# A change to a kernel

A Trainium2 kernel in raw Bass. Each change is traced through the code before it is run; then its result is given, and at the end why.

## The inputs

From the reference program:

~~~python
D_MODEL = 2048
BATCH = 1
SEQ = 256
DEPTH = 1
DEC_BATCH = 8
DEC_SEQ = 1
PAST_LEN = 256
PAGE_SIZE = 128
MIX_WIDTH = D_MODEL
ATT_WIDTH = MIX_WIDTH // 2
CONV_WIDTH = MIX_WIDTH - ATT_WIDTH
V_DIM = 128
N_ATT_HEADS = ATT_WIDTH // V_DIM
QK_HALF = V_DIM // 2
QK_DIM = 2 * QK_HALF
CONV_K = 3
N_GROUPS = 4
EXPERTS_PER_GROUP = 8
N_EXPERTS = N_GROUPS * EXPERTS_PER_GROUP
TOP_K = 2
D_EXPERT = D_MODEL // 4
MOE_BLOCK = 128
Q_BLOCK = 128
EPS = 1e-6
IN_COLS = 3 * ATT_WIDTH + 3 * CONV_WIDTH
kernel_name = "hybrid_diffattn_shortconv_hiermoe_step"
_drawn_inputs = setup_inputs
def setup_inputs(seed: int = 0) -> dict:
    key = jax.random.key(seed)
    ks = jax.random.split(key, 26)
    f32 = jnp.float32
    def nrm(k, shape, scale):
        return jax.random.normal(k, shape, f32) * scale
    n_pages = PAST_LEN // PAGE_SIZE
    n_used = DEC_BATCH * n_pages
    n_pool = n_used + max(1, n_used // 4)
    page_table = jax.random.permutation(ks[5], n_pool)[:n_used].reshape(DEC_BATCH, n_pages).astype(jnp.int32)
    return {
        "x_prompt": nrm(ks[0], (BATCH, SEQ, D_MODEL), 1.0),
        "x_sample": nrm(ks[1], (DEC_BATCH, DEC_SEQ, D_MODEL), 1.0),
        "cache_k": nrm(ks[2], (DEPTH, n_pool, PAGE_SIZE, N_ATT_HEADS, QK_DIM), 1.0),
        "cache_v": nrm(ks[3], (DEPTH, n_pool, PAGE_SIZE, N_ATT_HEADS, V_DIM), 1.0),
        "state_conv": nrm(ks[4], (DEPTH, DEC_BATCH, CONV_K - 1, CONV_WIDTH), 1.0),
        "page_table": page_table,
        "norm_mix": 1.0 + nrm(ks[6], (DEPTH, D_MODEL), 0.02),
        "w_in": nrm(ks[7], (DEPTH, D_MODEL, IN_COLS), D_MODEL ** -0.5),
        "g_q": 1.0 + nrm(ks[8], (DEPTH, QK_HALF), 0.02),
        "g_k": 1.0 + nrm(ks[9], (DEPTH, QK_HALF), 0.02),
        "lam_q1": nrm(ks[10], (DEPTH, QK_HALF), 0.1),
        "lam_k1": nrm(ks[11], (DEPTH, QK_HALF), 0.1),
        "lam_q2": nrm(ks[12], (DEPTH, QK_HALF), 0.1),
        "lam_k2": nrm(ks[13], (DEPTH, QK_HALF), 0.1),
        "g_sub": 1.0 + nrm(ks[14], (DEPTH, V_DIM), 0.02),
        "conv_w": nrm(ks[15], (DEPTH, CONV_K, CONV_WIDTH), CONV_K ** -0.5),
        "w_out": nrm(ks[16], (DEPTH, MIX_WIDTH, D_MODEL), MIX_WIDTH ** -0.5),
        "norm_ffn": 1.0 + nrm(ks[17], (DEPTH, D_MODEL), 0.02),
        "w_router_group": nrm(ks[18], (DEPTH, D_MODEL, N_GROUPS), D_MODEL ** -0.5),
        "b_router_group": nrm(ks[19], (DEPTH, N_GROUPS), 0.01),
        "w_router_expert": nrm(ks[20], (DEPTH, D_MODEL, N_EXPERTS), D_MODEL ** -0.5),
        "b_router_expert": nrm(ks[21], (DEPTH, N_EXPERTS), 0.01),
        "w_gate": nrm(ks[22], (DEPTH, N_EXPERTS, D_MODEL, D_EXPERT), D_MODEL ** -0.5),
        "w_up": nrm(ks[23], (DEPTH, N_EXPERTS, D_MODEL, D_EXPERT), D_MODEL ** -0.5),
        "w_down": nrm(ks[24], (DEPTH, N_EXPERTS, D_EXPERT, D_MODEL), D_EXPERT ** -0.5),
    }
def setup_inputs(seed=0):
    import zlib
    import numpy as np
    out = dict(_drawn_inputs(seed))
    spreads = {}
    factors = {'g_q': 3.228,
     'lam_q1': 5.193,
     'g_sub': 8.403,
     'b_router_group': 4.504,
     'b_router_expert': 26.83,
     'norm_ffn': 4.018}
    for name, (base, spread) in spreads.items():
        noise = np.random.default_rng([zlib.crc32(name.encode()), seed]).standard_normal(out[name].shape)
        drawn = base * np.exp(spread * noise) if base else spread * noise
        out[name] = __import__('jax').numpy.asarray(drawn.astype(out[name].dtype))
    for name, factor in factors.items():
        out[name] = (out[name] * factor).astype(out[name].dtype)
    return out
~~~

## The kernel

This version passes the check below. Parts that the changes do not touch are left out, as marked.

~~~python
from contextlib import ExitStack
import concourse.bass as bass
from concourse import mybir
F32 = mybir.dt.float32
I32 = mybir.dt.int32
ALU = mybir.AluOpType
ACT = mybir.ActivationFunctionType
AX = mybir.AxisListType
P = 128
D = 2048
KT = D // P
SEQ = 256
NB = 8
T = SEQ + NB
TT = 3
H = 8
HD = 128
HALF = HD // 2
ATT = H * HD
# ... lines 20 to 26 left out
NE = GROUPS * EPG
F = D // 4
FC = F // P
# ... lines 30 to 32 left out
SLOTS = 8
UNIT = 4096
UC = UNIT // KT
TPU = UC // P
EG = 4
C = P // EG
NG = NE // EG
PASS_SLOTS = NE * C
MAXPASS = -(-T // C)
UPE = 6
UPG = UPE * EG
RG = 8
RE = RG + NE
FRONT = ([("q", u) for u in range(4)] + [("k", u) for u in range(4)] + [("v", u) for u in range(4)]
# ... lines 47 to 51 left out
NFRONT = len(FRONT)
COLUMN = {"q": 0, "k": ATT, "v": 2 * ATT, "B": 3 * ATT, "C": 3 * ATT + CONV, "X": 3 * ATT + 2 * CONV}
TILES = ([("q", h) for h in range(H)] + [("k", h) for h in range(H)] + [("v", h) for h in range(H)]
# ... lines 55 to 63 left out
PPU = 4
CONSTS = [("ident", P), ("ones", P), ("eps", 1), ("slope", 1), ("neg_c1", 1), ("c0", 1), ("kth", MAXPASS), ("token", NB),
          ("fold", C), ("blk", P), ("sel", H * NB), ("dist", SEQ), ("kpos", PAST)]
CONST_AT, _n = {}, 0
for _name, _w in CONSTS:
    CONST_AT[_name] = (_n, _n + _w)
# ... lines 70 to 82 stand in the diff
for _s in STEPS:
    _n += 1 if _s[0] == 2 else 4
    ADDS_BY[_s] = _n
# ... lines 86 to 94 stand in the diff
X0_BANKS = (3, 4, 5, 6)
X1_BANKS = (0, 1, 2, 3)
class Steps:
    def __init__(self, eng, sem):
        self.eng, self.sem, self.n, self.base = eng, sem, 0, 0
# ... lines 100 to 107 left out
def build(nc, ins, outs):
    ctx = ExitStack()
    with ctx:
        def sb(name, shape, dt=F32):
            return ctx.enter_context(nc.sbuf_tensor(name, shape, dt))
        def sem(name):
            return ctx.enter_context(nc.semaphore(name))
        ring = sb("ring", [P, SLOTS, UNIT])
        xa = sb("xa", [P, TT, D])
        bc = sb("bc", [P, 2 * KT * T])
# ... lines 118 to 125 left out
        bank = [ctx.enter_context(nc.psum_tensor(f"bank{i}", [P, 512], F32)) for i in range(8)]
        def const(name):
            a, b = CONST_AT[name]
            return consts[:, a:b]
# ... lines 130 to 133 left out
        ident = const("ident")
# ... lines 135 to 171 left out
        nmax = piece(4)
# ... lines 173 to 193 left out
        y0 = KT * T
        sqy = [bc[:, y0 + T * i:y0 + T * i + T] for i in range(2)]
        sacc = bc[:, y0 + 2 * T:y0 + 3 * T]
        h2s = bc[0:NB, y0:y0 + D]
        sel = bc[:, y0 + 2048:y0 + 2432].rearrange("p (t s) -> p t s", t=TT)
        gate = bc[:, y0 + 2432:y0 + 2816].rearrange("p (t s) -> p t s", t=TT)
        gateT = bc[:, y0 + 2816:y0 + 3200].rearrange("p (t s) -> p t s", t=TT)
        g_sb = bc[:, y0 + 3200:y0 + 3712]
        u_sb = bc[:, y0 + 3712:y0 + 4224]
        wrv = bc[:, y0 + 2816:y0 + 2816 + KT * RE].rearrange("p (k e) -> p k e", k=KT)
        rbias = bc[:, y0 + 3460:y0 + 3460 + RE]
        logA = bc[64:64 + RE, y0 + 3500:y0 + 3500 + T]
        logitsT = bc[64:64 + RE, y0 + 3764:y0 + 3764 + T]
        outrows = bc[:, y0 + 4030:y0 + 4158]
# ... lines 208 to 214 stand in the diff
        actT = catf[:, 2 * D:2 * D + P].rearrange("p (c s) -> p c s", c=FC)
        scratch = tmp[:, 2560:4096]
# ... lines 217 to 241 left out
        slot_full = [sem(f"slot_full{i}") for i in range(SLOTS)]
# ... lines 243 to 253 left out
        x2_zero = sem("x2_zero")
# ... lines 255 to 299 left out
        o_ready = sem("o_ready")
# ... lines 301 to 313 left out
        y_T = sem("y_T")
        sums2 = sem("sums2")
        rms_ready = sem("rms_ready")
        h2_ready = sem("h2_ready")
        xa_ready = sem("xa_ready")
# ... lines 319 to 331 left out
        gate_ready = sem("gate_ready")
        gathered = sem("gathered")
        xrow_copied = sem("xrow_copied")
        xe_T = sem("xe_T")
        xe_ready = sem("xe_ready")
        gate_T = sem("gate_T")
        gateT_copied = sem("gateT_copied")
        g_done = sem("g_done")
        u_done = sem("u_done")
        g_copied = sem("g_copied")
        u_copied = sem("u_copied")
        folded = sem("folded")
        silu_done = sem("silu_done")
        hidden_ready = sem("hidden_ready")
        hidden_T = sem("hidden_T")
        act_ready = sem("act_ready")
        unit_used = sem("unit_used")
        half_used = sem("half_used")
        half_in = sem("half_in")
        end_in = sem("end_in")
        down_half = sem("down_half")
        down_done = sem("down_done")
        ye_copied = sem("ye_copied")
        mixed = sem("mixed")
        mix_added = sem("mix_added")
# ... lines 357 to 362 stand in the diff
        act_step = sem("act_step")
        def slot_of(n):
            return n % SLOTS
        front_total = [0] * SLOTS
# ... lines 367 to 373 left out
        def used_wait(eng, n):
            kind, u = FRONT[n]
            if kind == "KP":
                eng.wait_ge(page_sum, PPU * (u + 1))
            elif kind == "QB":
                eng.wait_ge(page_mul, 8 * (u + 1))
            elif kind == "VP":
                eng.wait_ge(s_pv, u + 1)
            else:
                eng.wait_ge(tile_done, TILE_AT[(kind, TPU * u + TPU - 1)] + 1)
        block = ctx.enter_context(nc.Block())
        @block.sync
        def _(sp):
# ... lines 387 to 391 left out
            for n, (kind, u) in enumerate(FRONT):
# ... lines 393 to 413 left out
                elif kind in ("KP", "VP"):
# ... lines 415 to 417 left out
                    for i in range(PPU):
                        j = u * PPU + i
                        page = sp.value_load(pages[0:1, j:j + 1], min_val=0, max_val=pool_rows.shape[0] - 1)
                        sp.dma_start(ring[:, s, i * ATT:(i + 1) * ATT],
                                     pool_rows[bass.ds(page, 1), :, :].rearrange("o s c -> s (o c)")
                                     ).then_inc(slot_full[s], 16)
                else:
                    c0 = COLUMN[kind] + u * UC
                    sp.dma_start(ring[:, s, :].rearrange("p (k c) -> p k c", k=KT),
                                 w_in[:, :, c0:c0 + UC]).then_inc(slot_full[s], 16)
# ... lines 428 to 467 stand in the diff
            sp.wait_ge(routed, 1)
            npass = sp.value_load(npass_sb[0:1, 0:1], min_val=1, max_val=MAXPASS)
            with sp.If(npass > 1):
                pairs(NG - 1, NG - 1)
                with sp.Fori(1, npass) as r:
                    with sp.Fori(0, NG) as g:
# ... lines 474 to 486 stand in the diff
            every = npass * (NG * NADDS)
            last = EG - 1
            def added(step, n):
                sp.wait_ge(mix_added, every + (ADDS_BY[step] + n))
            for n in range(4):
                added((0, last), n - 3)
                cols = slice(512 * n, 512 * n + 512)
# ... lines 494 to 503 left out
        def _(pe):
# ... lines 505 to 702 left out
            def keep_busy(n):
                for _ in range(n):
                    pe.matmul(bank[7][:, 0:P], ident, ident, start=True, stop=True)
# ... lines 706 to 729 left out
            def gather(j, it):
                if j == 0:
                    pe.wait_ge(sel_ready, it + 5)
                elif j == 1:
                    pe.wait_ge(sel_ready, it + 4)
                    pe.wait_ge(mix_added, it * NADDS + NADDS)
                for t in range(TT):
                    for c in range(4):
                        cols = slice(c * 512, (c + 1) * 512)
                        if t < 2:
                            lhs, rhs = sel[:, t, j * C:(j + 1) * C], h2[:, t, cols]
                        else:
# ... lines 742 to 904 stand in the diff
            act.dma_start(consts[:, 0:NFIRST], ins["consts"][:, 0:NFIRST]).then_inc(consts_in, 16)
            act.wait_ge(zeroed, 1)
            A(nmax[:, 1:2], nmax[:, 0:1], ACT.Sqrt)
# ... lines 908 to 1069 left out
            for at in Y_ORDER:
                if at is None:
                    continue
                t, g = at
                act.wait_ge(y_T, n_turned + 1)
                n = P if t < 2 else NB
                to = (h2[:, t, :] if t < 2 else h2s).rearrange("p (c m q) -> p m c q", c=4, m=4)[:, :, :, 32 * g:32 * g + 32]
# ... lines 1077 to 1088 stand in the diff
            A(gex, gex, ACT.Exp).then_inc(gexed, 1)
            A(ew, ew, ACT.Exp).then_inc(gexed, 1)
            act.wait_ge(x2_zero, 1)
# ... lines 1092 to 1122 stand in the diff
                act.wait_ge(row_moved, npass * (NG * 4) + (n + 1))
                act.dma_start(y[1][:, cols], xa[:, 1, cols]).then_inc(y_stored, 16)
        @block.vector
        def _(dve):
# ... lines 1127 to 1257 left out
                V.tensor_scalar(selfsel, const("sel"), rowsc[:, PAST:PAST + 1], None, ALU.mult).then_inc(s_probs, 1)
# ... lines 1259 to 1395 left out
            def select(a, b, each):
                for t in range(TT):
                    st.add(V.tensor_scalar(second[t][:, a:b], iota[:, a:b], pos2[:, t:t + 1], None, ALU.is_equal))
                    st.do(V.tensor_scalar(sel[:, t, a:b], iota[:, a:b], pos1[:, t:t + 1], srstd[:, t:t + 1], ALU.is_equal, ALU.mult))
                    ins_ = V.scalar_tensor_tensor(sel[:, t, a:b], second[t][:, a:b], srstd[:, t:t + 1], sel[:, t, a:b],
                                                  ALU.mult, ALU.add)
                    if each or t == TT - 1:
                        ins_.then_inc(sel_ready, 1)
                    else:
                        st.add(ins_)
# ... lines 1406 to 1412 stand in the diff
                dve.wait_ge(xe_T, half + 1)
                part = slice(2 * half, 2 * half + 2)
                V.tensor_tensor(xeT[0].rearrange("p (m c) s -> p m c s", m=4)[:, part],
                                bank[(5, 7)[half]][:, :].rearrange("p (m c s) -> p m c s", m=4, c=4)[:, part],
                                gffn.rearrange("p (m c) -> p m c", c=4).unsqueeze(3).to_broadcast([P, 4, 4, C])[:, part], ALU.mult
                                ).then_inc(xe_ready, 1)
            select(0, C, True)
            st.do(V.tensor_reduce(cmax, bank[3][:, TT * NE:(TT + 1) * NE], AX.X, ALU.max))
            st.do(V.tensor_scalar(cwork, const("kth"), cmax, None, ALU.is_lt))
            st.do(V.tensor_reduce(cpass, cwork, AX.X, ALU.add))
            V.memset(esum[:, 0:1], 0.0).then_inc(mix_added, NADDS)
            V.memset(esum[:, 1:2], 0.0).then_inc(mixed, NSTEPS)
# ... lines 1425 to 1432 stand in the diff
            st.do(V.tensor_tensor(w_n, w_n, gs, ALU.mult))
            st.do(V.reciprocal(w1.unsqueeze(2), w_n))
            st.do(V.tensor_tensor(w2.unsqueeze(2), w1.unsqueeze(2), ew, ALU.mult))
            dve.wait_ge(routed, 1)
            npass = dve.value_load(npass_sb[0:1, 0:1], min_val=1, max_val=MAXPASS)
            before = st.n
            with dve.Fori(0, npass) as r:
                with dve.Fori(0, NG) as g:
                    it = r * NG + g
# ... lines 1442 to 1454 left out
                    def mix_adds(step):
                        t, j = step
                        to = MIX_BANKS[step]
                        dve.wait_ge(mixed, it * NSTEPS + (NSTEPS + STEP_AT[step] + 1))
                        if t == 2:
                            V.tensor_tensor(xa[:, 2, 0:512], xa[:, 2, 0:512], bank[to[0]][:, :], ALU.add).then_inc(mix_added, 1)
                            return
                        for n in range(4):
                            cols = slice(n * 512, (n + 1) * 512)
# ... lines 1464 to 1486 stand in the diff
        @block.gpsimd
        def _(pool):
            G = nc.gpsimd
            G.memset(nmax[:, 0:1], 0.0).then_inc(zeroed, 1)
            G.memset(cold, 0.0).then_inc(cold_zero, 1)
# ... lines 1492 to 1520 left out
            pool.wait_ge(wr_in, 64)
            G.tensor_tensor(wrv, wrv, gffnT.unsqueeze(2).to_broadcast([P, KT, RE]), ALU.mult).then_inc(wr_ready, 1)
# ... lines 1523 to 1533 stand in the diff
LOOP_STEPS = (2 * TT - 1) + 1 + (3 * TT - 1)
def _constants():
# ... lines 1536 to 1543 left out
    put("fold", np.tile(np.eye(C), (EG, 1)))
    put("blk", np.kron(np.eye(2), np.ones((HALF, HALF))) / HALF)
    put("sel", np.tile(np.eye(H * NB), (2, 1)))
# ... lines 1547 to 1578 left out
~~~

## The check

Each version is built for the chip and then run in the instruction-level simulator with its race detector on. The run must end, and the outputs must be finite and agree with the reference within bounds. A version can fail by a data race, a semaphore race, a deadlock, NaN or inf, wrong values, a read of memory that it has not written, or a refusal by the build. The simulator fills memory that was never written with NaN and refuses most reads of bytes that still belong to an earlier tile. The race detector takes semaphore waits and drains, with what follows from them, as order. Queue order serves between TensorE's matmuls and transposes, except in the row-tile case below; on another engine it does not order a compute instruction's write after an earlier compute instruction's read, whatever the distance. It also counts as data races, when nothing orders them, two engines on one PSUM bank and 32-partition quadrant, reads included; two matmuls from different row tiles of one tiling mode into one bank and quadrant; and two Pool instructions in which different Q7 cores both read or both write the same 16 partitions, the cores being counted from each operand's start partition. A wait on an engine's compute instruction covers its earlier compute instructions. Most reads of SBUF or PSUM bytes last written under another tensor's name are refused, padding included.

## Change 1, to the kernel above

~~~diff
--- before.py
+++ after.py
@@ -70,13 +70,18 @@
     _n += _w
 NCONST = _n
 NFIRST = CONST_AT["fold"][0]
+LOADS = [("g", 0), ("u", 0), ("g", 1), ("u", 1), ("d", 0), ("g", 2), ("u", 2), ("d", 1), ("g", 3), ("u", 3), ("d", 2), ("d", 3)]
+LOAD_AT = {b: 2 * n for n, b in enumerate(LOADS)}
+FIRST_LOADS = (10, 11, 9, 12, 13, 14, 15)
+FIRST_SLOT = {**{m: m for m in range(SLOTS)}, 10: 0, 11: 2, 9: 1, 12: 3, 13: 4, 14: 5, 15: 6, **{m: m - 16 for m in range(16, UPG)}}
+FIRST_BEFORE = {10: 0, 11: 2, 9: 1, 12: 3, 13: 4, 14: 5, 15: 6, 16: 10, 17: 9, 18: 11, 19: 12, 20: 13, 21: 14, 22: 15, 23: 7}
 LATE = [("iota", P), ("tri", P), ("group", NE), ("pad", 512 - 2 * P - NE)]
 LATE_AT, _n = {}, 0
 for _name, _w in LATE:
     LATE_AT[_name] = (_n, _n + _w)
     _n += _w
 SLOPES = [2.0 ** (-8.0 * (h + 1) / H) for h in range(H)]
-STEPS = [(t, j) for j in range(EG - 1) for t in (0, 2, 1)] + [(0, EG - 1), (2, EG - 1)]
+STEPS = [(t, j) for j in range(EG - 2) for t in (0, 2, 1)] + [(t, j) for j in (EG - 2, EG - 1) for t in (0, 2)]
 NSTEPS = len(STEPS)
 STEP_AT = {s: n for n, s in enumerate(STEPS)}
 ADDS_BY, _n = {}, 0
@@ -86,9 +91,12 @@
 NADDS = _n
 MIX_BANKS = {s: (4, 5, 6, 7) for s in STEPS}
 MIX_BANKS.update({(2, j): (2,) for j in range(EG)})
+MIX_BANKS[(0, EG - 2)] = (2, 5, 6, 7)
+MIX_BANKS[(2, EG - 2)] = (5,)
 MIX_BANKS[(0, EG - 1)] = (5, 6, 7, 2)
 MIX_BANKS[(2, EG - 1)] = (5,)
 ROW_BANKS = (0, 1, 3, 4)
+GATE_BANK = (5, 5, 5, 6)
 Y_ORDER = [(0, g) for g in range(4)] + [(1, g) for g in range(4)] + [(2, 0), (2, 1), None, (2, 2), (2, 3)]
 Y_BANKS = (4, 1, 2, 0)
 NY = 12
@@ -208,7 +216,9 @@
         xeT = [bc[:, 512 * i:512 * i + 512].rearrange("p (k s) -> p k s", k=KT) for i in range(2)]
         ye = bc[:, 1024:1536]
         xrow = bc[:, 1536:2048]
-        hidden = bc[C:2 * C, 2048:2560]
+        hidden = bc[C:2 * C, y0:y0 + 512]
+        spare = xa[:, 0:2, :].rearrange("p a n -> p (a n)")
+        spare_half = bc[:, 2048:2048 + UNIT // 2]
         second = [late("tri"), late("pad")[:, 0:P], const("blk")]
         catf = cat[:, :, :].rearrange("p k t -> p (k t)")
         h2 = catf[:, 0:2 * D].rearrange("p (t d) -> p t d", t=2)
@@ -357,6 +367,9 @@
         row_mixed = sem("row_mixed")
         row_moved = sem("row_moved")
         xs_moved = sem("xs_moved")
+        spare_in = sem("spare_in")
+        spare_half_in = sem("spare_half_in")
+        x0_ready = sem("x0_ready")
         y_stored = sem("y_stored")
         state_stored = sem("state_stored")
         dve_step = sem("dve_step")
@@ -428,40 +441,55 @@
             wg = ins["w_gate"].rearrange("l (g j) (p k) f -> (l g) p j (k f)", j=EG, k=KT)
             wu = ins["w_up"].rearrange("l (g j) (p k) f -> (l g) p j (k f)", j=EG, k=KT)
             wd = ins["w_down"].rearrange("l (g j) (p k) d -> (l g) p j (k d)", j=EG, k=FC)
-            def stream_unit(g, j, i, s):
-                half = i % 2
-                src = (wg, wu, wd)[i // 2][bass.ds(g, 1), :, j, half * UNIT:(half + 1) * UNIT].rearrange("o p n -> p (o n)")
-                sp.dma_start(ring[:, s, :], src).then_inc(slot_full[s], 16)
+            def source(g, m):
+                kind, j = LOADS[m // 2]
+                src = {"g": wg, "u": wu, "d": wd}[kind][bass.ds(g, 1), :, j, (m % 2) * UNIT:(m % 2 + 1) * UNIT]
+                return src.rearrange("o p n -> p (o n)")
+            def stream_unit(g, m, s):
+                sp.dma_start(ring[:, s, :], source(g, m)).then_inc(slot_full[s], 16)
             def expert_used(m, it):
-                j, i = divmod(m, UPE)
-                if i in (0, 2):
-                    sp.wait_ge(unit_used, it * (2 * EG) + (2 * j + i // 2 + 1))
+                (kind, j), i = LOADS[m // 2 % len(LOADS)], m % 2
+                if i == 0 and kind != "d":
+                    sp.wait_ge(unit_used, it * (2 * EG) + (2 * j + (1 if kind == "g" else 2)))
                 else:
-                    sp.wait_ge({1: g_done, 3: u_done, 4: down_half, 5: down_done}[i], it * EG + (j + 1))
+                    done = {"g": g_done, "u": u_done, "d": (down_half, down_done)[i]}[kind]
+                    sp.wait_ge(done, it * EG + (j + 1))
             def pairs(g, it):
-                for m in range(UPG // 2):
-                    j, b = divmod(m, UPE // 2)
-                    s = slot_of(NFRONT + 2 * m)
-                    expert_used(2 * m + 1 - SLOTS, it)
-                    src = (wg, wu, wd)[b][bass.ds(g, 1), :, j, :].rearrange("o p n -> p (o n)")
+                for n in range(UPG // 2):
+                    kind, j = LOADS[n]
+                    s = slot_of(NFRONT + 2 * n)
+                    if 2 * n < SLOTS:
+                        expert_used(2 * n + 1 - SLOTS + UPG, it - 1)
+                    else:
+                        expert_used(2 * n + 1 - SLOTS, it)
+                    src = {"g": wg, "u": wu, "d": wd}[kind][bass.ds(g, 1), :, j, :].rearrange("o p n -> p (o n)")
                     sp.dma_start(ring[:, s:s + 2, :].rearrange("p a n -> p (a n)"), src).then_inc(slot_full[s], 16)
                     sp.sem_inc(slot_full[s + 1], 16)
                 sp.sem_inc(end_in, 16)
-            for m in range(UPG):
-                s = slot_of(NFRONT + m)
-                j, i = divmod(m, UPE)
-                if m < SLOTS:
-                    used_wait(sp, NFRONT + m - SLOTS)
-                elif m == SLOTS:
+            for m in range(SLOTS):
+                if m == 2:
+                    sp.wait_ge(o_ready, H + 1)
+                    sp.dma_start(spare, source(0, SLOTS)).then_inc(spare_in, 16)
+                used_wait(sp, NFRONT + m - SLOTS)
+                stream_unit(0, m, slot_of(NFRONT + m))
+            sp.wait_ge(y_T, NY)
+            sp.dma_start(spare_half, source(0, SLOTS + 1)[:, 0:UNIT // 2]).then_inc(spare_half_in, 16)
+            for m in FIRST_LOADS + tuple(range(16, UPG)):
+                s = slot_of(NFRONT + FIRST_SLOT[m])
+                if m == 10:
                     sp.wait_ge(half_used, 1)
-                    src = wu[0, :, j, 0:UNIT]
+                    src = source(0, m)
                     sp.dma_start(ring[:, s, 0:UNIT // 2], src[:, 0:UNIT // 2]).then_inc(half_in, 16)
-                    expert_used(0, 0)
+                    expert_used(FIRST_BEFORE[m], 0)
                     sp.dma_start(ring[:, s, UNIT // 2:], src[:, UNIT // 2:]).then_inc(slot_full[s], 16)
                     continue
-                else:
-                    expert_used(m - SLOTS, 0)
-                stream_unit(0, j, i, s)
+                if m == UPG - 1:
+                    sp.sem_inc(slot_full[s], 16)
+                expert_used(FIRST_BEFORE[m], 0)
+                if m == SLOTS + 1:
+                    sp.dma_start(ring[:, s, 0:UNIT // 2], source(0, m)[:, UNIT // 2:]).then_inc(slot_full[s], 16)
+                    continue
+                stream_unit(0, m, s)
             sp.sem_inc(end_in, 16)
             with sp.Fori(1, NG - 1) as g:
                 pairs(g, g)
@@ -474,13 +502,15 @@
                         pairs(g, r * NG + g)
             with sp.Else():
                 for m in range(UPG):
-                    j, i = divmod(m, UPE)
                     s = slot_of(NFRONT + m)
-                    expert_used(m - SLOTS, NG - 1)
+                    if m < SLOTS:
+                        expert_used(m - SLOTS + UPG, NG - 2)
+                    else:
+                        expert_used(m - SLOTS, NG - 1)
                     if m < UPG - 1:
-                        stream_unit(NG - 1, j, i, s)
+                        stream_unit(NG - 1, m, s)
                         continue
-                    src = wd[NG - 1, :, j, UNIT:2 * UNIT]
+                    src = source(NG - 1, m)
                     sp.dma_start(ring[:, s, 0:UNIT // 2], src[:, 0:UNIT // 2]).then_inc(slot_full[s], 16)
                     sp.dma_start(ring[:, s, UNIT // 2:], src[:, UNIT // 2:]).then_inc(end_in, 16)
             y = outs["y_prompt"].rearrange("o (t p) d -> (o t) p d", p=P)
@@ -742,163 +772,200 @@
                             lhs, rhs = sel[0:NB, t, j * C:(j + 1) * C], h2s[:, cols]
                         m = pe.matmul(bank[4][c * C:(c + 1) * C, :], lhs, rhs, start=t == 0, stop=t == TT - 1, skip_group_check=True)
                 m.then_inc(gathered, 1)
-            def turn_rows(e, parts=range(4)):
-                if parts[0] == 0:
-                    pe.wait_ge(xrow_copied, e + 1)
-                for m_ in parts:
-                    m = pe.transpose(bank[5][:, m_ * P:(m_ + 1) * P], xrow[:, m_ * P:(m_ + 1) * P], ident)
-                if parts[-1] == 3:
-                    m.then_inc(xe_T, 1)
-            def first_rows(half):
-                for t in range(TT):
+            def turn_rows(e):
+                pe.wait_ge(xrow_copied, e)
+                for m_ in range(4):
+                    m = pe.transpose(bank[7][:, m_ * P:(m_ + 1) * P], xrow[:, m_ * P:(m_ + 1) * P], ident)
+                m.then_inc(xe_T, 1)
+            def first_columns(half, tiles):
+                for t in tiles:
                     if half == 0:
                         pe.wait_ge(sel_ready, t + 1)
-                        if t == 0:
-                            pe.wait_ge(h2_ready, 9)
+                        pe.wait_ge(h2_ready, (4, 8, NY)[t])
+                    for k in range(8 * half, 8 * half + 8):
+                        m_, c = divmod(k, 4)
+                        block = slice(c * 512 + m_ * P, c * 512 + m_ * P + P)
+                        if t < 2:
+                            lhs, rhs = h2[:, t, block], sel[:, t, 0:C]
+                        else:
+                            lhs, rhs = h2s[:, block], sel[0:NB, t, 0:C]
+                        m = pe.matmul(bank[(5, 7)[half]][:, k * C:(k + 1) * C], lhs, rhs, start=t == 0, stop=t == TT - 1,
+                                      skip_group_check=True)
+                if tiles[-1] == TT - 1:
+                    m.then_inc(xe_T, 1)
+            keep_busy(12)
+            first_columns(0, (0, 1, 2))
+            first_columns(1, (0,))
+            def experts(it, first):
+                def weights(kind, j, i):
+                    m = LOAD_AT[(kind, j)] + i
+                    s = slot_of(NFRONT + (FIRST_SLOT[m] if first else m))
+                    if first:
+                        before = sum(FIRST_SLOT.get(x) == FIRST_SLOT[m] for x in range(m + 1))
+                        if m == UPG - 1:
+                            before += 1
+                        pe.wait_ge(slot_full[s], front_total[s] + 16 * before)
+                        if m == 10:
+                            pe.wait_ge(half_in, 16)
+                        return ring[:, s, :]
+                    before = sum(slot_of(NFRONT + x) == s for x in range(m + 1))
+                    for at in (slot_of(NFRONT + m - i), s)[:1 + i]:
+                        pe.wait_ge(slot_full[at], it * (16 * UPG // SLOTS) + (front_total[at] + 16 * before))
+                    return ring[:, s, :]
+                def unit_products(j, kind, i):
+                    b = 0 if kind == "g" else 1
+                    w = weights(kind, j, i).rearrange("p (k f) -> p k f", f=F)
+                    for x in range(8):
+                        k, c = 8 * i + x, x % 4
+                        m = pe.matmul(bank[b][c * C:(c + 1) * C, :], xeT[j % 2][:, k, :], w[:, x, :],
+                                      start=i == 0 and x < 4, stop=i == 1 and x >= 4, skip_group_check=True)
+                        if first and (j, kind, i, x) == (0, "g", 0, 3):
+                            m.then_inc(half_used, 1)
+                    m.then_inc((unit_used, (g_done, u_done)[b])[i], 1)
+                def fold(e):
+                    pe.wait_ge(g_copied, e + 1)
+                    pe.wait_ge(u_copied, e + 1)
+                    pe.matmul(bank[3][0:C, :], const("fold"), g_sb, start=True, stop=True, skip_group_check=True)
+                    pe.matmul(bank[3][C:2 * C, :], const("fold"), u_sb, start=True, stop=True, skip_group_check=True
+                              ).then_inc(folded, 1)
+                def turn_hidden(e):
+                    for c in range(FC):
+                        m = pe.transpose(bank[3][:, c * C:(c + 1) * C], hidden[:, c::FC], ident[C:2 * C, C:2 * C])
+                    m.then_inc(hidden_T, 1)
+                def down(j, i):
+                    if first and (j, i) == (0, 0):
+                        pe.wait_ge(spare_in, 16)
+                        w = spare.rearrange("p (c d) -> p c d", c=FC // 2)
+                    elif first and (j, i) == (0, 1):
+                        pe.wait_ge(spare_half_in, 16)
+                        w = weights("d", j, i)
+                    else:
+                        w = weights("d", j, i).rearrange("p (c d) -> p c d", c=FC // 2)
+                    for c in range(FC // 2):
+                        if (j, i, c) == (EG - 1, 1, 1):
+                            pe.wait_ge(end_in, it * 16 + 16)
+                        if first and (j, i) == (0, 1):
+                            wc = (spare_half, w[:, 0:UNIT // 2])[c]
+                        else:
+                            wc = w[:, c, :]
+                        for n in range(4):
+                            m = pe.matmul(bank[2][n * C:(n + 1) * C, :], actT[:, i * FC // 2 + c, :], wc[:, n * 512:(n + 1) * 512],
+                                          start=i == 0 and c == 0, stop=i == 1 and c == FC // 2 - 1, skip_group_check=True)
+                    m.then_inc((down_half, down_done)[i], 1)
+                def adds_done(step, n=0):
+                    pe.wait_ge(mix_added, it * NADDS + (NADDS + ADDS_BY[step] + n))
+                def mix(step):
+                    t, j = step
+                    to = MIX_BANKS[step]
+                    for n in range(4):
+                        rows_ = slice(n * C, (n + 1) * C)
                         if t == 2:
-                            pe.wait_ge(h2_ready, NY)
-                    for c in range(4):
-                        cols = slice(c * 512 + half * 256, c * 512 + half * 256 + 256)
-                        if t < 2:
-                            lhs, rhs = sel[:, t, 0:C], h2[:, t, cols]
+                            m = pe.matmul(bank[to[0]][rows_, :], gateT[rows_, 2, 0:C], ye[rows_, :],
+                                          start=True, stop=True, skip_group_check=True)
+                            continue
+                        m = pe.matmul(bank[to[n]][:, :], gateT[rows_, t, :], ye[rows_, :], start=True, stop=True)
+                    m.then_inc(mixed, 1)
+                def turn_gate(j):
+                    to = bank[GATE_BANK[j]]
+                    for t in range(TT):
+                        for c in range(4):
+                            m = pe.matmul(to[c * C:(c + 1) * C, t * P:(t + 1) * P], gate[:, t, j * C:(j + 1) * C], ident,
+                                          start=True, stop=True, skip_group_check=True)
+                    m.then_inc(gate_T, 1)
+                def residual(n):
+                    pe.matmul(bank[ROW_BANKS[n]][:, :], ident, xa[:, 1, n * 512:(n + 1) * 512], start=True, stop=False)
+                def mix_row(j, n):
+                    rows_ = slice(n * C, (n + 1) * C)
+                    m = pe.matmul(bank[ROW_BANKS[n]][:, :], gateT[rows_, 1, :], ye[rows_, :], start=False, stop=j == EG - 1)
+                    if j == EG - 1:
+                        m.then_inc(row_mixed, 1)
+                def next_rows(j):
+                    if j == 0:
+                        pe.wait_ge(mix_added, it * NADDS + NADDS)
+                        pe.wait_ge(row_moved, it * 4 + 4)
+                    gather((j + 1) % EG, it)
+                for j in range(EG):
+                    e = it * EG + j
+                    pe.wait_ge(xe_ready, 2 * e + 1)
+                    if j == 0:
+                        pe.wait_ge(row_moved, it * 4 + 2)
+                        unit_products(j, "g", 0)
+                        if first:
+                            first_columns(1, (1, 2))
+                        unit_products(j, "u", 0)
+                        pe.wait_ge(xe_ready, 2 * e + 2)
+                        unit_products(j, "g", 1)
+                        unit_products(j, "u", 1)
+                        next_rows(j)
+                    else:
+                        pe.wait_ge(xe_ready, 2 * e + 2)
+                        unit_products(j, "g", 0)
+                        if j == 1:
+                            pe.wait_ge(hidden_ready, e)
                         else:
-                            lhs, rhs = sel[0:NB, t, 0:C], h2s[:, cols]
-                        m = pe.matmul(bank[(4, 6)[half]][c * C:(c + 1) * C, 0:256], lhs, rhs, start=t == 0, stop=t == TT - 1,
-                                      skip_group_check=True)
-                m.then_inc(gathered, 1)
-            first_rows(0)
-            first_rows(1)
+                            pe.wait_ge(ye_copied, e - 1)
+                            pe.wait_ge(gateT_copied, e - 1)
+                            mix((0, j - 2))
+                            mix((2, j - 2))
+                        unit_products(j, "g", 1)
+                        if j == 1:
+                            turn_hidden(e - 1)
+                        if j >= 2:
+                            adds_done((0, j - 2))
+                            mix((1, j - 2))
+                            adds_done((1, j - 2), -3)
+                        next_rows(j)
+                        unit_products(j, "u", 0)
+                        if j >= 2:
+                            adds_done((1, j - 2))
+                            turn_gate(j - 1)
+                        unit_products(j, "u", 1)
+                        pe.wait_ge(act_ready, e)
+                    fold(e)
+                    turn_rows(e + 1)
+                    if j == 0:
+                        pe.wait_ge(gate_ready, it + 1)
+                        turn_gate(j)
+                        continue
+                    if j == EG - 1:
+                        residual(0)
+                        residual(1)
+                        residual(3)
+                    if j >= 2:
+                        adds_done((2, j - 2))
+                    down(j - 1, 0)
+                    pe.wait_ge(hidden_ready, e + 1)
+                    down(j - 1, 1)
+                    turn_hidden(e)
+                e = it * EG + EG - 1
+                pe.wait_ge(ye_copied, e)
+                pe.wait_ge(gateT_copied, e)
+                for n in (0, 1, 3):
+                    mix_row(EG - 2, n)
+                pe.wait_ge(xe_ready, 2 * e + 4)
+                mix((0, EG - 2))
+                pe.wait_ge(act_ready, e + 1)
+                residual(2)
+                adds_done((0, EG - 2), -1)
+                mix_row(EG - 2, 2)
+                mix((2, EG - 2))
+                turn_gate(EG - 1)
+                down(EG - 1, 0)
+                down(EG - 1, 1)
+                pe.wait_ge(ye_copied, e + 1)
+                pe.wait_ge(gateT_copied, e + 1)
+                adds_done((2, EG - 2))
+                mix((0, EG - 1))
+                for n in range(4):
+                    if n == 3:
+                        adds_done((0, EG - 1), -3)
+                    mix_row(EG - 1, n)
+                mix((2, EG - 1))
+            experts(0, True)
             pe.wait_ge(routed, 1)
             npass = pe.value_load(npass_sb[0:1, 0:1], min_val=1, max_val=MAXPASS)
-            for half in range(2):
-                pe.wait_ge(xrow_copied, half + 1)
-                for m_ in (2 * half, 2 * half + 1):
-                    m = pe.transpose(bank[(5, 7)[half]][:, m_ * P:(m_ + 1) * P], xrow[:, m_ * P:(m_ + 1) * P], ident)
-                m.then_inc(xe_T, 1)
-            with pe.Fori(0, npass) as r:
-                with pe.Fori(0, NG) as g:
-                    it = r * NG + g
-                    def weights(j, i):
-                        m = j * UPE + i
-                        s = slot_of(NFRONT + m)
-                        before = sum(slot_of(NFRONT + x) == s for x in range(m + 1))
-                        for at in (slot_of(NFRONT + m - i % 2), s)[:1 + i % 2]:
-                            pe.wait_ge(slot_full[at], it * (16 * UPG // SLOTS) + (front_total[at] + 16 * before))
-                        if m == SLOTS:
-                            pe.wait_ge(half_in, 16)
-                        return ring[:, s, :]
-                    def unit_products(j, b, i):
-                        w = weights(j, 2 * b + i).rearrange("p (k f) -> p k f", f=F)
-                        for x in range(8):
-                            k, c = 8 * i + x, x % 4
-                            m = pe.matmul(bank[b][c * C:(c + 1) * C, :], xeT[j % 2][:, k, :], w[:, x, :],
-                                          start=i == 0 and x < 4, stop=i == 1 and x >= 4, skip_group_check=True)
-                            if (j, b, i, x) == (0, 0, 0, 3):
-                                m.then_inc(half_used, 1)
-                        m.then_inc((unit_used, (g_done, u_done)[b])[i], 1)
-                    def fold(e):
-                        pe.wait_ge(g_copied, e + 1)
-                        pe.wait_ge(u_copied, e + 1)
-                        pe.matmul(bank[3][0:C, :], const("fold"), g_sb, start=True, stop=True, skip_group_check=True)
-                        pe.matmul(bank[3][C:2 * C, :], const("fold"), u_sb, start=True, stop=True, skip_group_check=True
-                                  ).then_inc(folded, 1)
-                    def turn_hidden(e):
-                        for c in range(FC):
-                            m = pe.transpose(bank[3][:, c * C:(c + 1) * C], hidden[:, c::FC], ident[C:2 * C, C:2 * C])
-                        m.then_inc(hidden_T, 1)
-                    def down(j, i):
-                        w = weights(j, 4 + i).rearrange("p (c d) -> p c d", c=FC // 2)
-                        for c in range(FC // 2):
-                            if (j, i, c) == (EG - 1, 1, 1):
-                                pe.wait_ge(end_in, it * 16 + 16)
-                            for n in range(4):
-                                m = pe.matmul(bank[2][n * C:(n + 1) * C, :], actT[:, i * FC // 2 + c, :], w[:, c, n * 512:(n + 1) * 512],
-                                              start=i == 0 and c == 0, stop=i == 1 and c == FC // 2 - 1, skip_group_check=True)
-                        m.then_inc((down_half, down_done)[i], 1)
-                    def adds_done(step, n=0):
-                        pe.wait_ge(mix_added, it * NADDS + (NADDS + ADDS_BY[step] + n))
-                    def mix(step):
-                        t, j = step
-                        to = MIX_BANKS[step]
-                        for n in range(4):
-                            rows_ = slice(n * C, (n + 1) * C)
-                            if t == 2:
-                                m = pe.matmul(bank[to[0]][rows_, :], gateT[rows_, 2, 0:C], ye[rows_, :],
-                                              start=True, stop=True, skip_group_check=True)
-                                continue
-                            m = pe.matmul(bank[to[n]][:, :], gateT[rows_, t, :], ye[rows_, :], start=True, stop=True)
-                        m.then_inc(mixed, 1)
-                    def turn_gate(j):
-                        for t in range(TT):
-                            for c in range(4):
-                                m = pe.matmul(bank[5][c * C:(c + 1) * C, t * P:(t + 1) * P], gate[:, t, j * C:(j + 1) * C], ident,
-                                              start=True, stop=True, skip_group_check=True)
-                        m.then_inc(gate_T, 1)
-                    def residual(n):
-                        pe.matmul(bank[ROW_BANKS[n]][:, :], ident, xa[:, 1, n * 512:(n + 1) * 512], start=True, stop=False)
-                    def mix_rows():
-                        for n in range(4):
-                            rows_ = slice(n * C, (n + 1) * C)
-                            if n == 3:
-                                adds_done((0, EG - 1), -3)
-                            pe.matmul(bank[ROW_BANKS[n]][:, :], gateT[rows_, 1, :], ye[rows_, :], start=False, stop=True
-                                      ).then_inc(row_mixed, 1)
-                    for j in range(EG):
-                        e = it * EG + j
-                        pe.wait_ge(xe_ready, 2 * e + 1)
-                        if j == 0:
-                            pe.wait_ge(row_moved, it * 4 + 1)
-                        unit_products(j, 0, 0)
-                        pe.wait_ge(xe_ready, 2 * e + 2)
-                        if j >= 1:
-                            pe.wait_ge(ye_copied, e)
-                            if j >= 2:
-                                adds_done((1, j - 2))
-                            mix((0, j - 1))
-                            mix((2, j - 1))
-                        unit_products(j, 0, 1)
-                        if j >= 1:
-                            adds_done((0, j - 1))
-                            mix((1, j - 1))
-                            adds_done((1, j - 1), -3)
-                            gather((j + 1) % EG, it)
-                        else:
-                            pe.wait_ge(mix_added, it * NADDS + NADDS)
-                            pe.wait_ge(row_moved, it * 4 + 4)
-                        unit_products(j, 1, 0)
-                        if j >= 1:
-                            adds_done((1, j - 1))
-                            turn_gate(j)
-                        else:
-                            gather(1, it)
-                        unit_products(j, 1, 1)
-                        if j == EG - 1:
-                            pe.wait_ge(g_copied, e + 1)
-                            residual(0)
-                        fold(e)
-                        if j == 0:
-                            pe.wait_ge(gate_ready, it + 1)
-                            turn_gate(j)
-                        pe.wait_ge(gateT_copied, e + 1)
-                        turn_rows(e + 2, (0, 1, 2))
-                        if j == EG - 1:
-                            residual(1)
-                        pe.wait_ge(hidden_ready, e + 1)
-                        turn_rows(e + 2, (3,))
-                        turn_hidden(e)
-                        if j == EG - 1:
-                            residual(3)
-                        pe.wait_ge(act_ready, e + 1)
-                        if j >= 1:
-                            adds_done((2, j - 1))
-                        down(j, 0)
-                        down(j, 1)
-                    residual(2)
-                    pe.wait_ge(ye_copied, it * EG + EG)
-                    pe.wait_ge(xe_ready, it * (2 * EG) + (2 * EG + 2))
-                    mix((0, EG - 1))
-                    mix_rows()
-                    mix((2, EG - 1))
+            with pe.Fori(1, npass * NG) as it:
+                experts(it, False)
         @block.scalar
         def _(act):
             A = nc.scalar.activation
@@ -1077,12 +1144,9 @@
                 A(to, bank[Y_BANKS[n_turned % 4]][0:n, :].rearrange("p (q m c) -> p m c q", m=4, c=4), ACT.Copy).then_inc(h2_ready, 1)
                 n_turned += 1
             def copy_rows(e):
-                act.wait_ge(gathered, e + 1)
-                act.wait_ge(xe_T, e)
+                act.wait_ge(gathered, e)
+                act.wait_ge(xe_T, e + 1)
                 A(xrow, bank[4][:, :], ACT.Copy).then_inc(xrow_copied, 1)
-            for half in range(2):
-                act.wait_ge(gathered, half + 1)
-                A(xrow[:, half * 256:half * 256 + 256], bank[(4, 6)[half]][:, 0:256], ACT.Copy).then_inc(xrow_copied, 1)
             act.wait_ge(stored[0], STORED[0] + 16)
             act.wait_ge(stored[1], STORED[1] + 16 * NB)
             act.wait_ge(gex_ready, 1)
@@ -1092,31 +1156,42 @@
             for n in range(4):
                 A(xa[n * C:n * C + NB, 2, 0:512].rearrange("p (q m c) -> p q m c", m=4, c=4),
                   h2s.rearrange("p (c m q) -> p q m c", c=4, m=4)[:, 32 * n:32 * n + 32], ACT.Copy).then_inc(xs_moved, 1)
+            A(nmax[:, 2:3], nmax[:, 0:1], ACT.Silu)
+            def experts(it, first):
+                def copy_gate(e, j):
+                    act.wait_ge(gate_T, e + 1)
+                    A(gateT, bank[GATE_BANK[j]][:, 0:TT * P].rearrange("p (t s) -> p t s", t=TT), ACT.Copy).then_inc(gateT_copied, 1)
+                def copy_ye(e):
+                    act.wait_ge(down_done, e + 1)
+                    A(ye, bank[2][:, :], ACT.Copy).then_inc(ye_copied, 1)
+                for j in range(EG):
+                    e = it * EG + j
+                    act.wait_ge(g_done, e + 1)
+                    A(g_sb, bank[0][:, :], ACT.Copy).then_inc(g_copied, 1)
+                    copy_rows(e + 1)
+                    if j >= 2:
+                        copy_gate(e - 1, j - 1)
+                    act.wait_ge(folded, e + 1)
+                    A(hidden, bank[3][0:C, :], ACT.Silu).then_inc(silu_done, 1)
+                    if j == 0:
+                        copy_gate(e, j)
+                        continue
+                    copy_ye(e - 1)
+                    if first and j == 1:
+                        for n in range(4):
+                            A(xa[:, 0, 512 * n:512 * n + 512].rearrange("p (q m c) -> p q m c", m=4, c=4),
+                              h2[:, 0, :].rearrange("p (c m q) -> p q m c", c=4, m=4)[:, 32 * n:32 * n + 32], ACT.Copy
+                              ).then_inc(x0_ready, 1)
+                copy_gate(it * EG + EG - 1, EG - 1)
+                copy_ye(it * EG + EG - 1)
+                for n in range(4):
+                    act.wait_ge(row_mixed, it * 4 + (n + 1))
+                    A(xa[:, 1, n * 512:(n + 1) * 512], bank[ROW_BANKS[n]][:, :], ACT.Copy).then_inc(row_moved, 1)
+            experts(0, True)
             act.wait_ge(routed, 1)
             npass = act.value_load(npass_sb[0:1, 0:1], min_val=1, max_val=MAXPASS)
-            with act.Fori(0, npass) as r:
-                with act.Fori(0, NG) as g:
-                    it = r * NG + g
-                    for j in range(EG):
-                        e = it * EG + j
-                        act.wait_ge(g_done, e + 1)
-                        A(g_sb, bank[0][:, :], ACT.Copy).then_inc(g_copied, 1)
-                        def copy_gate():
-                            act.wait_ge(gate_T, e + 1)
-                            act.wait_ge(mixed, it * NSTEPS + (NSTEPS + (STEP_AT[(1, j - 1)] + 1 if j else 0)))
-                            A(gateT, bank[5][:, 0:TT * P].rearrange("p (t s) -> p t s", t=TT), ACT.Copy).then_inc(gateT_copied, 1)
-                        if j >= 1:
-                            copy_gate()
-                        copy_rows(e + 2)
-                        act.wait_ge(folded, e + 1)
-                        A(hidden, bank[3][0:C, :], ACT.Silu).then_inc(silu_done, 1)
-                        if j == 0:
-                            copy_gate()
-                        act.wait_ge(down_done, e + 1)
-                        A(ye, bank[2][:, :], ACT.Copy).then_inc(ye_copied, 1)
-                    for n in range(4):
-                        act.wait_ge(row_mixed, it * 4 + (n + 1))
-                        A(xa[:, 1, n * 512:(n + 1) * 512], bank[ROW_BANKS[n]][:, :], ACT.Copy).then_inc(row_moved, 1)
+            with act.Fori(1, npass * NG) as it:
+                experts(it, False)
             y = outs["y_prompt"].rearrange("o (t p) d -> (o t) p d", p=P)
             for n in range(4):
                 cols = slice(512 * n, 512 * n + 512)
@@ -1406,7 +1481,7 @@
             def gain(e, j):
                 dve.wait_ge(xe_T, e + 1)
                 V.tensor_tensor(xeT[j % 2].rearrange("p (m c) s -> p m c s", m=4),
-                                bank[5][:, :].rearrange("p (m c s) -> p m c s", m=4, c=4),
+                                bank[7][:, :].rearrange("p (m c s) -> p m c s", m=4, c=4),
                                 gffn.rearrange("p (m c) -> p m c", c=4).unsqueeze(3).to_broadcast([P, 4, 4, C]), ALU.mult
                                 ).then_inc(xe_ready, 2)
             def first_gain(half):
@@ -1425,8 +1500,8 @@
             V.memset(esum[:, 2:3], 0.0).then_inc(row_moved, 4)
             V.tensor_copy(npass_sb[0:1, 0:1], cpass[0:1, :]).then_inc(routed, 1)
             first_gain(0)
+            select(C, P, False)
             first_gain(1)
-            select(C, P, False)
             dve.wait_ge(gexed, 2)
             st.add(V.tensor_reduce(gs, gex, AX.X, ALU.add))
             st.do(V.tensor_scalar(w_n, ew, 1.0, None, ALU.add))
@@ -1464,23 +1539,26 @@
                             V.tensor_tensor(xa[:, t, cols], xa[:, t, cols], bank[to[n]][:, :], ALU.add).then_inc(mix_added, 1)
                     for j in range(EG):
                         e = it * EG + j
-                        if j == 1:
-                            dve.wait_ge(xa_ready, 8)
+                        if j == 2:
+                            dve.wait_ge(x0_ready, 4)
                             dve.wait_ge(xs_moved, 4)
-                        if j >= 1:
+                            dve.wait_ge(xa_ready, 4)
+                        if j >= 2:
                             for t in (0, 2, 1):
-                                if (t, j) == (1, 1):
+                                if (t, j) == (1, 2):
                                     dve.wait_ge(row_moved, it * 4 + 4)
-                                mix_adds((t, j - 1))
+                                mix_adds((t, j - 2))
                         dve.wait_ge(u_done, e + 1)
                         V.tensor_copy(u_sb, bank[1][:, :]).then_inc(u_copied, 1)
+                        gain(e + 2, j + 1)
                         dve.wait_ge(silu_done, e + 1)
                         V.tensor_tensor(hidden, hidden, bank[3][C:2 * C, :], ALU.mult).then_inc(hidden_ready, 1)
                         dve.wait_ge(hidden_T, e + 1)
                         V.tensor_copy(actT, bank[3][:, 0:P].rearrange("p (c s) -> p c s", c=FC)).then_inc(act_ready, 1)
-                        gain(e + 2, j + 1)
                         if j == EG - 2:
                             select(0, P, False)
+                    for t in (0, 2):
+                        mix_adds((t, EG - 2))
                     for t in (0, 2):
                         mix_adds((t, EG - 1))
             assert st.n - before == LOOP_STEPS, st.n - before
@@ -1523,11 +1601,10 @@
             pool.wait_ge(o_ready, H + 1)
             G.memset(xa[:, 2, 0:512], 0.0).then_inc(x2_zero, 1)
             pool.dma_start(consts[:, late0:late0 + 512], ins["late"]).then_inc(late_in, 16)
-            pool.wait_ge(xe_ready, 1)
-            for t in range(2):
-                for g in range(4):
-                    G.tensor_copy(xa[:, t, 512 * g:512 * g + 512].rearrange("p (q m c) -> p q m c", m=4, c=4),
-                                  h2[:, t, :].rearrange("p (c m q) -> p q m c", c=4, m=4)[:, 32 * g:32 * g + 32]).then_inc(xa_ready, 1)
+            pool.wait_ge(down_half, 1)
+            for g in range(4):
+                G.tensor_copy(xa[:, 1, 512 * g:512 * g + 512].rearrange("p (q m c) -> p q m c", m=4, c=4),
+                              h2[:, 1, :].rearrange("p (c m q) -> p q m c", c=4, m=4)[:, 32 * g:32 * g + 32]).then_inc(xa_ready, 1)
     return nc
 VECS = 10
 STORED = (32 * H, 32 * H)
~~~

### Trace

1. Hunks in diff order.
- Constants: new `LOADS` order, `FIRST_*` slot maps, `STEPS` without (1, 2), changed `MIX_BANKS`, `GATE_BANK`.
- Buffers: `hidden` moves to `bc[C:2*C, y0:y0+512]`; `spare` is `xa[:, 0:2]`; `spare_half` is `bc[:, 2048:4096]`.
- Semaphores `spare_in`, `spare_half_in`, `x0_ready` are added.
- SP: the stream follows `LOADS`; d0 goes to the spares.
- PE: `first_rows` and its transposes become `first_columns` in banks 5 and 7; `turn_rows` uses bank 7; `experts` is software-pipelined, with trip 0 unrolled.
- ACT: the same split, and x0 copies. DVE: mixes lag by two, `gain` moves up. Pool: copies only tile 1, after `down_half` 1.

2. Do the first-trip slots agree? `LOADS` numbers g0 0-1, u0 2-3, g1 4-5, u1 6-7, d0 8-9, g2 10-11, u2 12-13, d1 14-15, g3 16-17, u3 18-19, d2 20-21, d3 22-23. Slot 0 holds 0, 10, 16; slot 1 holds 1, 9, 17; slot 2 holds 2, 11, 18; slots 3 to 6 likewise hold three. `FIRST_BEFORE` names the previous holder each time (17 after 9, 18 after 11). Slot 7 holds only 7 and 23, so `sp.sem_inc(slot_full[s], 16)` supplies the third 16 and PE adds one to `before`: it waits for 48. Could that increment serve the wait for load 7? SP has waited for `down_done` 2 (load 15) before it, and PE passes u1 first. It cannot.

3. Load 10: `half_used` comes after four k-blocks of 512 columns, exactly 2048, so the first half may be refilled; the second waits for `unit_used` 1. PE waits for `slot_full` and `half_in`. Load 9: columns 0:2048 go to `spare_half`, the rest to slot 1's first half; `wc = (spare_half, w[:, 0:UNIT // 2])[c]` matches both. The bytes agree.

4. Are the spares free? `spare` is written after `o_ready` H+1, `spare_half` after `y_T` 12. Earlier users of these bytes are in lines left out, so this is not decided here. `spare` is reused by Pool after `down_half` 1 and by ACT after `down_done` 1, both after its only reader `down(0, 0)`. `hidden` is on partitions 32 to 63, clear of `h2s` on 0 to 7.

5. Can the rotated loop deadlock? Trip 0, j = 0: PE runs g0 first half with `xe_ready` 1, then `first_columns(1, (1, 2))` raises `xe_T` to 2, DVE's `first_gain(1)` raises `xe_ready` to 2. `gather(1)` makes `gathered` 1; ACT's `copy_rows(1)` needs `gathered` 1 and `xe_T` 2; `turn_rows(1)` needs `xrow_copied` 1 and raises `xe_T` to 3; `gain(2, 1)` needs 3 and raises `xe_ready` to 4. At j = 1 PE waits for 3 and 4, then `hidden_ready` 1, which DVE gives after that gain; `turn_hidden(0)` gives `hidden_T` 1 and `act_ready` 1, which PE awaits before `fold(1)`. For a middle trip each count shifts by 4 per `it` (8 for `xe_ready`). At j = 3 `gather(0)` needs `sel_ready` it+5, from `select(0, P, False)` after j = 2's `hidden_T`, which PE has already raised. No cycle shows.

6. Banks in the loop tail. `mix((0, 2))` takes 2, 5, 6, 7: bank 2 was read under `ye_copied` e, 5 under `gateT_copied` e, 7 under `xe_ready` 2e+4. `adds_done((0, 2), -1)` frees 2, 5, 6 before `mix((2, 2))` in 5, `turn_gate(3)` in 6 and `down(3)` in 2. `mix((0, 3))` waits for `adds_done((2, 2))` and `gateT_copied` e+1. `residual` banks 0 and 1 follow `g_copied`/`u_copied`, 4 follows `xrow_copied`, and 3 follows `act_ready` e+1. Next trip, banks 0 and 1 wait for `row_moved` 4it+2 and the rest for 4it+4. These are ordered by waits.

7. x tiles: DVE waits for `x0_ready` 4, `xs_moved` 4, `xa_ready` 4 at j = 2 before the first add. PE's `residual` at j = 3 follows `adds_done((1, 1))`, hence Pool's copy of tile 1. Ordered.

8. Do the `first_columns` operands give the right layout? lhs is `h2[:, t, block]` (128 rows, 128 columns from c*512+m*128), rhs `sel[:, t, 0:C]`; the output is 128 partitions by 32 columns at k*32 with k = 4m+c. `first_gain` reads `(m c s)`, the same place. The index arithmetic is right.

9. Do its accumulation groups survive? The lines are `for t in tiles:` outside, `for k in range(8 * half, 8 * half + 8):` inside, and `bank[(5, 7)[half]][:, k * C:(k + 1) * C], lhs, rhs, start=t == 0, stop=t == TT - 1`. Thus eight groups are open in one bank, each spanning all four quadrants. The Trainium skill's PSUM page says a starting matmul clears the written bits of the whole 2 KiB bank in every quadrant it writes, and that a group whose bits another start has cleared overwrites its partial sum with its next matmul, without an error.

10. By hand, bank 5: at t = 0, k = 0 starts and sets columns 0:32. k = 1 starts, clears those bits and sets 32:64. After k = 7 only columns 224:256 have bits set. At t = 1, k = 0 has start False and clear bits in 0:32: it overwrites tile 0's sum and sets the bits. k = 1 to 6 do the same; only k = 7 adds. At t = 2 all eight add. So k = 0 to 6 hold tiles 1 and 2 only. Bank 7: t = 0 runs for k = 8 to 15 before the experts, t = 1 and 2 after g0's first half; k = 8 to 14 lose tile 0 likewise, k = 15 keeps it.

11. Is there an escape? `skip_group_check=True` silences the group check, not the bits. The removed `first_rows` wrote `bank[(4, 6)[half]][c * C:(c + 1) * C, 0:256]`, one group per quadrant, and `gather` still writes `bank[4][c * C:(c + 1) * C, :]` that way; neither has two groups in one bank and quadrant. `keep_busy` touches bank 7 before, which changes nothing.

12. Effect: tile 0 is prompt tokens 0 to 127. Any of them in the first pass of expert 0 has 14 of 16 feature blocks zero in `xeT[0]`: where `sel` has no tile 1 or 2 token in a slot, the overwrite writes zero. The values stay finite. The mix then adds that expert's output, weighted by the gates, to those rows. With 264 tokens, two experts each and 32 experts, about 16 reach an expert, roughly half of them from tile 0, so finite wrong rows in the prompt output are expected.

13. Weighing: the waits traced show no cycle and no missing order; the left-out earlier users of the spares are the only open place. The bit clearing in `first_columns` happens on every schedule, since PE writes in order, and raises no error. The forecast is that the run ends with finite outputs that differ from the reference.

Verdict before the run: it gives wrong values (chance of passing: 7 in 100).

### Result

The version failed with a data race.

~~~text
RaceCondition: Single-core race (core 0)
READ(bc) without proper synchronization with prior op WRITE(bc) which is Activation instruction #259, but this READ is only synchronized with Activation instructions through #258.
Prior Instruction I-4249 : ACT Activation wait:S[y_T]>=9 out=[dt.float32@bc_set+4224:[[8448, 8], [128, 4], [512, 4], [1, 32]]] in=[dt.float32@bank4_set:[[512, 8], [1, 16], [16, 32]], 0, 1, 0] func=ActivationFunctionType.Copy  update:S[h2_ready]++1
Current Instruction I-4262 : ACT Activation wait:S[x2_zero]>=1 out=[dt.float32@xa_set+4096:[[6144, 8], [1, 512]]] in=[dt.float32@bc_set+4224:[[8448, 8], [1, 32], [128, 4], [512, 4]], 0, 1, 0] func=ActivationFunctionType.Copy  update:S[xs_moved]++1
~~~

## Trying a fix

Current I-4262 copies `h2s` (8 rows of `bc` from 4224, `y0 = KT * T`) and increments `xs_moved`. Prior I-4249, `y_T>=9`, wrote the first quarter of tile 2 there, Activation's #259; order reaches only #258. Both run on ACT, whose queue is no completion wait. The change deleted ACT's `act.wait_ge(gathered, half + 1)`: PE's `first_rows` had awaited `h2_ready` `NY`, so `gathered` brought ACT's own writes back. ACT needs `h2_ready` `NY` before these four copies; waiting on its own semaphore leaves PE's order alone. The `x0_ready` copies and Pool's follow `down_done` and `down_half`, behind `first_columns`, and are covered. Separately, steps 9 and 10's cleared written bits would still spoil the sums: only the first matmul of each bank may start.

~~~diff
--- before.py
+++ after.py
@@ -790,5 +790,5 @@
                         else:
                             lhs, rhs = h2s[:, block], sel[0:NB, t, 0:C]
-                        m = pe.matmul(bank[(5, 7)[half]][:, k * C:(k + 1) * C], lhs, rhs, start=t == 0, stop=t == TT - 1,
+                        m = pe.matmul(bank[(5, 7)[half]][:, k * C:(k + 1) * C], lhs, rhs, start=t == 0 and k % 8 == 0, stop=t == TT - 1,
                                       skip_group_check=True)
                 if tiles[-1] == TT - 1:
@@ -1154,4 +1154,5 @@
             A(ew, ew, ACT.Exp).then_inc(gexed, 1)
             act.wait_ge(x2_zero, 1)
+            act.wait_ge(h2_ready, NY)
             for n in range(4):
                 A(xa[n * C:n * C + NB, 2, 0:512].rearrange("p (q m c) -> p q m c", m=4, c=4),
~~~

`h2_ready` reaches 12 by ACT's own earlier copies, so the new wait cannot block and covers all four writes of `h2s`. With one start per bank, k = 0 or 8 clears the bits, the other seven groups overwrite at tile 0, and tiles 1 and 2 add. The remaining risk is another race that the first one hid, chiefly over earlier users of `spare` and `spare_half` in left-out lines. A pass is more likely than not. Chance of passing: 69 in 100.

The patched version passed the check.

The run confirms both edits together: the version passes, though it was not run on a chip. Neither edit was run alone, so the start flag rests on the PSUM rule, not on this result. The patch cures the fault. The new wait asks for a little more than each copy needs: copy `n` reads only the quarter of `h2s` that brings `h2_ready` to 9 + `n`, so only the last of the four needs 12. The removed path through `gathered` gave 12 as well. The early tile 0 part of `first_columns(1, (0,))` stays. The earlier users of `spare` and `spare_half` are in left-out lines, so the passing run, not the printed code, shows that the check finds no race there.

## Why change 1 failed

The check's text decides it: outside TensorE, order comes from waits, drains and what follows from them, so a queue does not make its own earlier write complete.

Chip harm is unclear: the Trainium skill's VectorE page reports stale same-engine reads, one of a ScalarE accumulator output, between neighbouring instructions. Here other instructions intervene.

The trace in hindsight. Step 7 went wrong. It listed `xs_moved` 4 among the waits of DVE's consumer and closed with "Ordered.", without asking what orders the copies that raise it. Step 1 left out the removed ACT block, so its transitive cover was never missed, and step 13's "no missing order" and "the only open place" are false. Listing the waits between the `h2_ready` copies and the `xs_moved` copies would have left only `stored`, `gex_ready` and `x2_zero`, none of which the printed lines tie to `h2_ready` 12.

Steps 9 to 11 name a real second fault by the PSUM page. Its wrong values were never seen in a run: the race was reported first, and the patched version removes both. A sound prediction of wrong values does not rule out an earlier race report.

To carry over. When a change deletes a wait on another engine, check whether that wait also ordered the same engine's later accesses after its own earlier ones to the same bytes, and, where queue order does not serve, find the wait or drain that now covers the last of those earlier accesses.
